# A change to a kernel

A Trainium2 kernel in Tile for eight cores. Each change is traced through the code before it is run; then its result is given, and at the end why.

## The inputs

From the reference program:

~~~python
D_MODEL = 1024
BATCH = 1
SEQ = 512
DEPTH = 2
CHUNK = 64
N_MIXERS = 2
N_LAYERS_A = (DEPTH + 1) // 2
N_LAYERS_B = DEPTH // 2
A_HEADS = 8
A_HEAD_DIM = 64
A_V_DIM = 2 * A_HEAD_DIM
Q_BLOCK = 128
T5_BUCKETS = 32
T5_MAX_DIST = 1024
B_HEADS = 16
B_HEAD_DIM = D_MODEL // B_HEADS
LEFT_CHUNKS = 8
BAND = (LEFT_CHUNKS + 1) * CHUNK
MAX_REL = 256
N_EXPERTS = 16
N_GROUPS = 4
E_PER_GROUP = N_EXPERTS // N_GROUPS
TOPK_GROUPS = 1
TOP_K = 2
D_FF_EXPERT = 512
NORM_EPS = 1e-6
NEG_INF = -1e30
kernel_name = "hybrid_diffattn_chunkattn_grouped_moe"
_drawn_inputs = setup_float32
def setup_float32(seed: int = 0) -> dict:
    key = jax.random.key(0)
    ks = jax.random.split(key, 24)
    D, F, E = D_MODEL, D_FF_EXPERT, N_EXPERTS
    nrm = lambda k, shape, s: jax.random.normal(k, shape, jnp.float32) * s
    gain = lambda k, shape: 1.0 + 0.02 * jax.random.normal(k, shape, jnp.float32)
    return {
        "x": nrm(ks[0], (BATCH, SEQ, D), 1.0),
        "c": nrm(ks[1], (BATCH, D), 1.0),
        "ada_w": nrm(ks[2], (DEPTH, D, 6 * D), 0.5 * D ** -0.5),
        "ada_b": nrm(ks[3], (DEPTH, 6 * D), 0.01),
        "norm_mix_g": gain(ks[4], (DEPTH, D)),
        "norm_ffn_g": gain(ks[5], (DEPTH, D)),
        "t5_bias": nrm(ks[6], (T5_BUCKETS, A_HEADS), 0.2),
        "a_w_qkv": nrm(ks[7], (N_LAYERS_A, D, 3 * D), D ** -0.5),
        "a_q_gain": gain(ks[8], (N_LAYERS_A, A_HEAD_DIM)),
        "a_k_gain": gain(ks[9], (N_LAYERS_A, A_HEAD_DIM)),
        "a_lambda": nrm(ks[10], (N_LAYERS_A, 4, A_HEAD_DIM), 0.1),
        "a_subln_g": gain(ks[11], (N_LAYERS_A, A_V_DIM)),
        "a_w_o": nrm(ks[12], (N_LAYERS_A, D, D), D ** -0.5),
        "b_w_qkv": nrm(ks[13], (N_LAYERS_B, D, 3 * D), D ** -0.5),
        "b_q_gain": gain(ks[14], (N_LAYERS_B, B_HEAD_DIM)),
        "b_k_gain": gain(ks[15], (N_LAYERS_B, B_HEAD_DIM)),
        "b_rel_bias": nrm(ks[16], (N_LAYERS_B, B_HEADS, 2 * MAX_REL + 1), 0.2),
        "b_w_o": nrm(ks[17], (N_LAYERS_B, D, D), D ** -0.5),
        "router_w": nrm(ks[18], (D, E), D ** -0.5),
        "router_bias": nrm(ks[19], (E,), 0.01),
        "moe_w_gate": nrm(ks[20], (DEPTH, E, D, F), D ** -0.5),
        "moe_w_up": nrm(ks[21], (DEPTH, E, D, F), D ** -0.5),
        "moe_w_down": nrm(ks[22], (DEPTH, E, F, D), F ** -0.5),
    }
def setup_float32(seed=0):
    import zlib
    import numpy as np
    out = dict(_drawn_inputs(seed))
    spreads = {}
    factors = {'norm_mix_g': 4.612,
     'a_q_gain': 7.605,
     'a_k_gain': 5.93,
     'a_subln_g': 3.519,
     'b_q_gain': 8.0,
     'b_k_gain': 8.0,
     'b_rel_bias': 4.97}
    for name, (base, spread) in spreads.items():
        noise = np.random.default_rng([zlib.crc32(name.encode()), seed]).standard_normal(out[name].shape)
        drawn = base * np.exp(spread * noise) if base else spread * noise
        out[name] = __import__('jax').numpy.asarray(drawn.astype(out[name].dtype))
    for name, factor in factors.items():
        out[name] = (out[name] * factor).astype(out[name].dtype)
    return out
def setup_inputs():
    return {k: jnp.asarray(v).astype(jnp.bfloat16) for k, v in setup_float32(0).items()}
~~~

## The kernel

This version passes the check below. Parts that the changes do not touch are left out, as marked.

~~~python
import math
import numpy as np
import ml_dtypes
import concourse.bass as bass
from concourse import mybir
ACT = mybir.ActivationFunctionType
ALU = mybir.AluOpType
AX = mybir.AxisListType
BF = mybir.dt.bfloat16
FH = mybir.dt.float16
FR = mybir.dt.float32r
F32 = mybir.dt.float32
G = [list(range(8))]
EPS = 1e-6
NEG = -1e30
ALLAX = ("core_a", "core_b", "hbm")
def input_shard_spec():
    return {
        "t5_bias": (None, ALLAX),
        "b_rel_bias": (None, ALLAX, None),
        "a_w_o": (None, None, "hbm"),
        "b_w_o": (None, None, "hbm"),
        "moe_w_gate": (None, ALLAX, None, None),
        "moe_w_up": (None, ALLAX, None, None),
        "moe_w_down": (None, ALLAX, None, None),
    }
def _bucket(rel):
    ret = 16 if rel > 0 else 0
    n = abs(rel)
    if n < 8:
        return ret + n
    large = 8 + int(np.float32(math.log(n / 8.0)) / np.float32(math.log(128.0)) * 8)
    return ret + min(large, 15)
def kernel(tc, ins, outs):
    nc = tc.nc
    out = outs[0]
    ins = {k: v[tuple(slice(None) for _ in v.shape)] for k, v in ins.items()}
    V, S, PE, GP, SP = nc.vector, nc.scalar, nc.tensor, nc.gpsimd, nc.sync
# ... lines 39 to 41 left out
    iota = np.tile(np.arange(1, 129, dtype=np.float32)[None], (128, 1))
# ... lines 43 to 61 left out
    r8_d = nc.inline_tensor(r8, name="rows8")
    pid = SP.partition_id()
    vecA_d = nc.dram_tensor("vecA_d", (1, 640), BF)
    vecB_d = nc.dram_tensor("vecB_d", (2, 640), BF)
    import contextlib
    with contextlib.ExitStack() as st:
        wp = st.enter_context(tc.tile_pool(name="weights", bufs=1))
        cp = st.enter_context(tc.tile_pool(name="consts", bufs=1))
        act = st.enter_context(tc.tile_pool(name="acts", bufs=1))
        work = st.enter_context(tc.tile_pool(name="work", bufs=2))
        small = st.enter_context(tc.tile_pool(name="small", bufs=4))
        ps = st.enter_context(tc.tile_pool(name="ps", bufs=1, space=bass.MemoryType.PSUM))
        def P1(name="one", dt=F32):
            return ps.tile([128, 512] if dt == F32 else [128, 1024], dt, tag="one", bufs=8, name=name)
        PEO = lambda: tc.manual_schedule(engines={mybir.EngineType.PE})
        def after(*instrs):
            es = contextlib.ExitStack()
            for x_ in instrs:
                es.enter_context(tc.issue_after(x_.ins))
            return es
        epst = cp.tile([128, 1], F32, name="epst")
        V.memset(epst[:], EPS)
# ... lines 84 to 86 left out
        cT = cp.tile([128, 8], BF, name="cT")
        SP.dma_start(out=cT[:], in_=ins["c"][0, :].rearrange("(p t) -> p t", t=8))
        adasrc = [ins["ada_w"][L].rearrange("(p t) n -> p t n", t=8) for L in range(2)]
        adaA = wp.tile([128, 8, 256], BF, tag="ada0", name="adaA")
        for m in range(2):
            SP.dma_start(out=adaA[:, :, m * 128:(m + 1) * 128], in_=adasrc[0][:, :, bass.ds(pid * 128 + m * 1024, 128)])
        def XH(shape, dt, name):
            return act.tile(shape, dt, tag="xh", bufs=4, name=name)
        xall0 = [XH([128, 2, 1024], BF, f"xall0_{i}") for i in range(2)]
        xsrc = ins["x"][0].rearrange("(b p) d -> p b d", p=128)
        wqkv = [wp.tile([128, 8, 384], BF, name=f"wqkv{L}") for L in range(2)]
        big = []
        hold = []
        def bdma(o, i):
            ins_ = SP.dma_start(out=o, in_=i)
            if len(big) >= 3:
                tc.add_manual_dep(ins_.ins, big[-3], mybir.DependencyInfo(mybir.DependencyClass.Sync, mybir.DependencyReason.DATA),
                                  reason="throttle")
            if hold:
                tc.add_manual_dep(ins_.ins, hold[0], mybir.DependencyInfo(mybir.DependencyClass.Sync, mybir.DependencyReason.DATA),
                                  reason="hold")
            big.append(ins_.ins.name)
            return ins_
        def load_qkv(L, f, ss_=(0, 1, 2)):
            src = ins[["a_w_qkv", "b_w_qkv"][L]][0].rearrange("(t p) n -> p t n", p=128)
            for s in ss_:
                f(wqkv[L][:, :, s * 128:(s + 1) * 128], src[:, :, bass.ds(pid * 128 + s * 1024, 128)])
        for i in range(2):
            SP.dma_start(out=xall0[i][:], in_=xsrc[:, 2 * i:2 * i + 2, :])
        load_qkv(0, lambda o, i: SP.dma_start(out=o, in_=i), (0, 1))
        vecs = cp.tile([44, 128], BF, name="vecs")
        vecg = cp.tile([5, 128], BF, name="vecg")
        S.dma_start(out=vecs[32:34, :], in_=ins["ada_b"][0, :].rearrange("(m q) -> m q", q=1024)[0:2, bass.ds(apid * 128, 128)])
        S.dma_start(out=vecs[0:16, :], in_=ins["norm_mix_g"].rearrange("l (t q) -> (l t) q", q=128))
        S.dma_start(out=vecs[16:32, :], in_=ins["norm_ffn_g"].rearrange("l (t q) -> (l t) q", q=128))
        S.dma_start(out=vecs[34:38, :], in_=ins["ada_b"][0, bass.ds(apid * 512 + 2048, 512)].rearrange("(j q) -> j q", q=128))
        S.dma_start(out=vecs[38:44, :], in_=ins["ada_b"][1, bass.ds(apid * 768, 768)].rearrange("(j q) -> j q", q=128))
        cbf = cp.tile([128, 7, 128], FH, name="cbft")
        GP.dma_start(out=cbf[:].rearrange("p a b -> p (a b)"), in_=cbf_d[:, :])
        ident, J, tri_t, blko, ones, ones128, iota_t = [cbf[:, i, :] for i in range(7)]
        identb = cp.tile([128, 128], BF, name="identb")
        V.tensor_copy(identb[:], ident)
        vdum = cp.tile([128, 1], FH, name="vdum")
        V.tensor_copy(vdum[:], iota_t[:, bass.ds(vpid, 1)])
        for i, nme in enumerate(["a_q_gain", "a_k_gain", "b_q_gain", "b_k_gain"]):
            GP.dma_start(out=vecg[i:i + 1, :].rearrange("a (r q) -> a r q", r=2),
                         in_=ins[nme][:, :].unsqueeze(1).to_broadcast([1, 2, 64]))
        GP.dma_start(out=vecg[4:5, :], in_=ins["a_subln_g"][:, :])
        t5 = cp.tile([32, 1], BF, name="t5")
        GP.dma_start(out=t5[:], in_=ins["t5_bias"][:, :])
        t5oh = cp.tile([32, 640], BF, name="t5oh_t")
        GP.dma_start(out=t5oh[:], in_=oh_d[:, :])
        vB = cp.tile([2, 640], BF, name="vB")
        GP.dma_start(out=vB[:, 255:640], in_=ins["b_rel_bias"][0, :, 0:385])
        r8t = cp.tile([8, 641], F32, name="r8t")
        GP.dma_start(out=r8t[:], in_=r8_d[:, :])
        ctab = cp.tile([128, 34], F32, name="ctab")
        lamt = cp.tile([128, 256], BF, name="lamt")
        rwb = cp.tile([128, 8, 16], BF, name="rwb")
        rbb = cp.tile([128, 16], BF, name="rbb")
        xres = act.tile([128, 512], BF, name="xres")
        def loads_small():
            SP.dma_start(out=ctab[:], in_=tab_d[bass.ds(pid, 1), :].to_broadcast([128, 34]))
            SP.dma_start(out=lamt[:], in_=ins["a_lambda"].rearrange("a l d -> a (l d)").to_broadcast([128, 256]))
            SP.dma_start(out=rwb[:], in_=ins["router_w"].rearrange("(t p) e -> p t e", p=128))
            SP.dma_start(out=rbb[:], in_=ins["router_bias"].unsqueeze(0).to_broadcast([128, 16]))
            SP.dma_start(out=xres[:], in_=ins["x"][0][bass.ds((pid // 2) * 128, 128), bass.ds((pid % 2) * 512, 512)])
        wo = [wp.tile([128, 8, 512], BF, name=f"wo{L}") for L in range(2)]
        def load_wo(L):
            src = ins[["a_w_o", "b_w_o"][L]][0].rearrange("(t p) n -> p t n", p=128)
            for h in range(2):
                bdma(wo[L][:, 4 * h:4 * h + 4, :], src[:, 4 * h:4 * h + 4, :])
        wg, wu, wd = [[], []], [[], []], [[], []]
        def load_moe(L):
            for e in range(2):
                wg[L].append(wp.tile([128, 8, 512], BF, tag=f"wg{e}", name=f"wg{L}{e}"))
                wu[L].append(wp.tile([128, 8, 512], BF, tag=(f"ada{e}" if L else f"wu0{e}"), name=f"wu{L}{e}"))
                wd[L].append(wp.tile([128, 4, 1024], BF, tag=f"wd{e}", name=f"wd{L}{e}"))
# ... lines 165 to 173 left out
        def loads_rest():
            adaB = wp.tile([128, 8, 512], BF, tag="ada1", name="adaB")
            for h in range(2):
                bdma(adaB[:, 4 * h:4 * h + 4, :], adasrc[0][:, 4 * h:4 * h + 4, bass.ds(pid * 512 + 2048, 512)])
            load_wo(0)
            load_moe(0)
            ada1 = wp.tile([128, 8, 768], BF, tag="ada0", name="ada1")
            for h in range(4):
                bdma(ada1[:, 2 * h:2 * h + 2, :], adasrc[1][:, 2 * h:2 * h + 2, bass.ds(pid * 768, 768)])
            load_qkv(1, bdma)
            load_wo(1)
            return adaB, ada1
        AGP = dict(repeat="R p f -> S p R f")
        A2P = dict(rearrange="R p S f -> S p R f")
        class coll:
            def __init__(self, *outs_):
                self.outs = outs_
            def __enter__(self):
                self.cm = tc.collective(replica_groups=G, shared_outs=[o for o in self.outs], sems=len(self.outs))
                self.cc = self.cm.__enter__()
                self.inc = {}
                return self
            def send(self, k, i, kw):
                self.inc[k] = self.cc.remote_dma_broadcast_einops(self.outs[k], i, remote_sem=self.cc.sems[k], **kw)
            def get(self, k):
                self.cc.wait_inc(self.cc.sems[k], self.inc[k], acquire=[self.outs[k]])
            def __exit__(self, *a):
                return self.cm.__exit__(*a)
        def AG(o, i, kw=AGP):
            with coll(o) as c_:
                c_.send(0, i, kw)
                c_.get(0)
        def A2A(o, i):
            AG(o, i, A2P)
        c32 = cp.tile([128, 8], F32, name="c32")
        V.tensor_copy(c32[:], cT[:])
        th = cp.tile([128, 8], F32, name="cth")
        S.activation(th[:], c32[:], ACT.Exp, scale=-1.0)
        silu = cp.tile([128, 8, 2], BF, name="siluc")
# ... lines 213 to 217 left out
        identf = cp.tile([128, 128], F32, name="identf")
        V.tensor_copy(identf[:], ident)
        vt = cp.tile([128, 44], F32, name="vtf")
        vg = cp.tile([128, 5], F32, name="vgf")
        def vec_T(dst, src, n):
            vp_ = P1("vt", BF)
            PE.transpose(vp_[:, 0:n], src[:], identb[0:n, 0:n])
            V.tensor_copy(dst[:], vp_[:, 0:n])
        def last(eng):
            return next(type("I", (), {"ins": i_}) for i_ in reversed(nc.cur_bb.bb.instructions) if i_.engine == eng.engine)
        def ada_mm(w, n, brow, name, pre=None):
            mp = P1("modps")
            for j in range(n):
                for t in range(8):
                    PE.matmul(mp[:, 2 * j:2 * j + 2], lhsT=w[:, t, j * 128:(j + 1) * 128], rhs=silu[:, t, :],
                              start=(t == 0), stop=(t == 7))
            if pre:
                pre(last(PE))
            mm = cp.tile([128, n], F32, name=name)
            V.tensor_reduce(mm[:], mp[:, 0:2 * n].rearrange("p (j s) -> p j s", s=2), AX.X, ALU.add)
            V.tensor_tensor(mm[:], mm[:], vt[:, brow:brow + n], ALU.add)
            ma = cp.tile([128, 8, n], F32, name=name + "all")
            AG(ma[:], mm[:])
            return ma
        def sync_dep(a, b):
            tc.add_manual_dep(a.ins, b.ins.name, mybir.DependencyInfo(mybir.DependencyClass.Sync, mybir.DependencyReason.DATA),
                              reason="order")
        def warm(n, pin=None, rhs=None, lhsT=None):
            wt = P1("warm")
            for k in range(n):
                mm = PE.matmul(wt[:], lhsT=identb[:] if lhsT is None else lhsT, rhs=wo[0][:, 0, :] if rhs is None else rhs,
                               start=True, stop=True)
                if k == 0 and pin is not None:
                    sync_dep(mm, pin)
        class M:
            pass
        MD = [M(), M()]
        def mods_mix(L, sh, sc):
            o = MD[L]
            o.sh1 = sh
            o.A1 = cp.tile([128, 8], F32, name=f"A1_{L}")
            V.scalar_tensor_tensor(o.A1[:], sc, 1.0, vt[:, 8 * L:8 * L + 8], ALU.add, ALU.mult)
        def mods_ffn(L, g1, sh2, sc2, g2):
            o = MD[L]
            o.sh2 = sh2
            o.A2 = cp.tile([128, 8], F32, name=f"A2_{L}")
            V.scalar_tensor_tensor(o.A2[:], sc2, 1.0, vt[:, 16 + 8 * L:24 + 8 * L], ALU.add, ALU.mult)
            def sel(src, name):
                r = cp.tile([128, 4], F32, name=name)
                V.tensor_scalar(r[:], src[:, 0:4], s0, None, ALU.mult)
                V.scalar_tensor_tensor(r[:], src[:, 4:8], s1, r[:], ALU.mult, ALU.add)
                return r
            rows = []
            for nm, src in (("g1", g1), ("g2", g2)):
                gs = sel(src, f"{nm}s{L}")
                dg = work.tile([128, 4, 128], FH, tag="b512", bufs=6, name="gdiag")
# ... lines 274 to 277 left out
                row = cp.tile([128, 512], F32, tag=f"{nm}row", name=f"{nm}row{L}")
# ... lines 279 to 282 left out
            Arw = cp.tile([128, 4, 16], F32, name=f"Arw{L}")
            V.tensor_tensor(Arw[:], rwsel[:], A2s[:].unsqueeze(2).to_broadcast([128, 4, 16]), ALU.mult)
            o.Ahl = cp.tile([128, 4, 2, 16], FH, name=f"Ahl{L}")
            V.tensor_copy(o.Ahl[:, :, 0, :], Arw[:])
            V.tensor_tensor(o.Ahl[:, :, 1, :], Arw[:], o.Ahl[:, :, 0, :], ALU.subtract)
            shl = cp.tile([128, 2, 8], FH, name=f"shl{L}")
# ... lines 289 to 295 left out
            o.off = cp.tile([128, 16], F32, name=f"off{L}")
            V.tensor_copy(o.off[:], op[:, 0:16])
        def pow_(o, i):
            S.activation(o, i, ACT.Ln, bias=epst[:])
            S.activation(o, o, ACT.Exp, scale=-0.5)
        blkr = cp.tile([128, 128], FR, name="blkr")
        V.tensor_copy(blkr[:], blko)
        ones128r = cp.tile([128, 128], FR, name="ones128r")
        V.tensor_copy(ones128r[:], ones128)
        def prep_tiles(L):
            o = MD[L]
            o.whi = act.tile([128, 8, 384], FH, tag="whi", name="whi")
            o.qsh = act.tile([8, 256], FR, tag="qsh", name="qsh")
            o.vsh = act.tile([128, 128], F32, tag="vsh", name="vsh")
        def prep_w(L):
            o, w = MD[L], wqkv[L]
            o.wlo = act.tile([128, 8, 256], FH, tag="xg", name="wlo") if L == 0 else None
            for t in range(8):
                if t % 2:
                    S.activation(o.whi[:, t, 0:256], w[:, t, 0:256], ACT.Copy, scale=o.A1[:, t:t + 1])
                else:
                    V.tensor_scalar(o.whi[:, t, 0:256], w[:, t, 0:256], o.A1[:, t:t + 1], None, ALU.mult)
            for t in range(8):
                if L and t % 2:
                    V.tensor_scalar(o.whi[:, t, 256:384], w[:, t, 256:384], o.A1[:, t:t + 1], None, ALU.mult)
                else:
                    S.activation(o.whi[:, t, 256:384], w[:, t, 256:384], ACT.Copy, scale=o.A1[:, t:t + 1])
            if L == 0:
                for t in range(8):
                    V.scalar_tensor_tensor(o.wlo[:, t, :], w[:, t, 0:256], o.A1[:, t:t + 1], o.whi[:, t, 0:256],
                                           ALU.mult, ALU.subtract)
        def prep_sh(L):
            o, w = MD[L], wqkv[L]
            shb = small.tile([128, 8], FH, tag="shbq", name="shbq")
            V.tensor_copy(shb[:], o.sh1)
            sp = P1("shps")
            for t in range(8):
                PE.matmul(sp[:, 0:384], lhsT=shb[:, t:t + 1].to_broadcast([128, 128]), rhs=w[:, t, :], start=(t == 0), stop=(t == 7))
            V.tensor_scalar(o.qsh[:], sp[0:8, 0:256], r8t[:, 640:641], None, ALU.mult)
            V.tensor_copy(o.vsh[:], sp[:, 256:384])
        def stats(ms):
            lnv = small.tile([128, 4], F32, tag="lnv", name="lnv")
            S.activation(lnv[:], ms, ACT.Ln, bias=epst[:])
            se = small.tile([128, 2, 4], F32, tag="se", name="se")
            S.activation(se[:, 0, :], lnv[:], ACT.Exp, scale=0.5)
            V.tensor_scalar(se[:, 1, :], ms, EPS, EPS, ALU.add, ALU.mult)
            rstd = small.tile([128, 4], F32, tag="rstdc", name="rstdc")
            S.activation(rstd[:], lnv[:], ACT.Exp, scale=-0.5)
            rp = P1("rowps")
            PE.matmul(rp[0:8, 0:128], lhsT=se[:].rearrange("p k b -> p (k b)"), rhs=identf[:], start=True, stop=True)
            rows = act.tile([8, 4, 128], FR, tag="rows", name="rows")
            V.tensor_tensor(rows[:], rp[0:8, 0:128].unsqueeze(1).to_broadcast([8, 4, 128]),
                            r8t[:, 0:512].rearrange("p (b f) -> p b f", b=4), ALU.mult)
            return rstd, rows[:].rearrange("p b f -> p (b f)")
        def qkv(L, xT, torder, ms, side=None, st_after=()):
            o = MD[L]
            qps = [P1("qps"), P1("kps")]
            vpb = [P1("vps0"), P1("vps1")]
            v = act.tile([128, 4, 128], FH, tag="v", name="v")
            nrm = []
            for g in range(2):
# ... lines 357 to 362 left out
                if g == 0:
                    with after(*st_after):
                        rstd, rows = stats(ms)
            if L == 0:
                prep_sh(0)
            def vproj(b):
                vp = vpb[b // 2][:, (b % 2) * 128:(b % 2) * 128 + 128]
                for t in torder:
                    PE.matmul(vp, lhsT=xT(t, b), rhs=o.whi[:, t, 256:384], start=(t == torder[0]), stop=(t == torder[-1]))
            def fin(s):
                if L == 0:
                    for t in torder:
                        PE.matmul(qps[s][:], lhsT=o.wlo[:, t, s * 128:(s + 1) * 128], rhs=xT(t), start=False, stop=False)
                PE.matmul(qps[s][:], lhsT=o.qsh[:, s * 128:(s + 1) * 128], rhs=rows, start=False, stop=True)
                sq = work.tile([128, 512], FR, tag="f512", bufs=4, name="sq")
                S.activation(sq[:], qps[s][:], ACT.Square)
                return sq
            def norm(s, sq):
                sp = P1("ssps")
                PE.matmul(sp[:], lhsT=blkr[:], rhs=sq[:], start=True, stop=False)
                PE.matmul(sp[:], lhsT=ones8r[:], rhs=rows, start=False, stop=True)
                rs = work.tile([128, 512], F32, tag="f512", bufs=4, name="rs")
                S.activation(rs[:], sp[:], ACT.Ln)
                S.activation(rs[:], rs[:], ACT.Exp, scale=-0.5)
                qn = act.tile([128, 512], F32 if L == 0 else FH, tag=f"qn{s}", name=f"qn{s}")
                V.scalar_tensor_tensor(qn[:], qps[s][:], (qg[L][:], kg[L])[s], rs[:], ALU.mult, ALU.mult)
                nrm.append(qn)
# ... lines 390 to 404 left out
        def attention(L, qn, kn, v):
            o2 = act.tile([128, 4, 2, 128], FH, tag="o2", name="o2")
            op = P1("oTps")
            ST = {}
            def score(i):
                K = (i + 1) * 128
                nmax = small.tile([128, 2], F32, tag="nmax", name="nmax")
                p = work.tile([128, 2, 512], FH, tag="p", bufs=3, name="p")
                sums = small.tile([128, 2], F32, tag="sums", name="sums")
                dg = work.tile([128, 2, 128], FH, tag="pdiag", bufs=4, name="pdiag")
                r = small.tile([128, 2], F32, tag="rr", name="rr")
# ... lines 416 to 429 left out
            NM = 1 if L == 0 else 2
            def A(i):
                K = (i + 1) * 128
                p, dg = ST[i]
                aTs = []
                for n in range(NM):
# ... lines 436 to 440 left out
                    aT = work.tile([128, 512], FH, tag="b512", bufs=6, name="aT")
# ... lines 442 to 447 left out
            def B(i):
# ... lines 449 to 457 left out
                if L == 0:
                    sq = work.tile([128, 128], FR, tag="sqi", bufs=2, name="sqi")
# ... lines 460 to 464 left out
            def C(i):
                if L:
                    return
                oi = op[:, i * 128:(i + 1) * 128]
                sp = P1("ssps")
                PE.matmul(sp[:, 0:128], lhsT=ones128r[:], rhs=ST[i][:], start=True, stop=True)
                rs = work.tile([128, 128], F32, tag="rsi", bufs=2, name="rsi")
                pow_(rs[:], sp[:, 0:128])
                V.scalar_tensor_tensor(o2[:, i, 0, :], oi, sub[:], rs[:], ALU.mult, ALU.mult)
                V.tensor_copy(o2[:, i, 1, :], o2[:, i, 0, :])
# ... lines 475 to 500 left out
            oall = act.tile([128, 8, 128], FH, tag="oall", name="oall")
            A2A(oall[:], o2[:].rearrange("p b h f -> p (b h) f"))
            return oall
        def proj(L, oall, xr):
            o = MD[L]
            x2 = act.tile([128, 512], F32, tag="x2f", name="x2f")
            x2b = act.tile([128, 2, 256], FH, tag="x2b", name="x2b")
            pk = small.tile([128, 17], F32, tag="pk", name="pk")
            hls = []
            yp2 = [P1(f"yps{c}") for c in range(2)]
            for c in range(2):
                for h in range(8):
                    PE.matmul(yp2[c][:, 0:256], lhsT=oall[:, h, :], rhs=wo[L][:, h, c * 256:c * 256 + 256], start=(h == 0), stop=(h == 7))
            for c in range(2):
                cs = slice(c * 256, c * 256 + 256)
                yp = yp2[c]
                tmp = work.tile([128, 256], F32, tag="f512", bufs=4, name="xtmp")
                V.tensor_tensor(tmp[:], yp[:, 0:256], o.g1row[:, cs], ALU.mult)
                V.tensor_tensor(x2[:, cs], tmp[:], xr[:, cs], ALU.add)
                tp = P1("x2tps")
                for j in range(2):
                    PE.transpose(tp[:, j * 128:(j + 1) * 128], x2[:, c * 256 + j * 128:c * 256 + (j + 1) * 128], identf[:])
                hl = work.tile([128, 2, 2, 128], FH, tag="b512", bufs=6, name="x2hl")
                S.copy(hl[:, 0, :, :].rearrange("p a b -> p (a b)"), tp[:, 0:256])
                V.tensor_tensor(hl[:, 1, :, :].rearrange("p a b -> p (a b)"), tp[:, 0:256],
                                hl[:, 0, :, :].rearrange("p a b -> p (a b)"), ALU.subtract)
                hls.append(hl)
                S.copy(x2b[:, c, :], x2[:, cs])
            jnk = work.tile([128, 512], BF, tag="b512", bufs=6, name="jnk")
            S.activation(jnk[:], x2[:], ACT.Square, scale=1 / 32.0, accum_out=pk[:, 16:17])
            lp_ = P1("lgps")
            for c in range(2):
                for j in range(2):
                    J_ = 2 * c + j
                    PE.matmul(lp_[:, 0:32], lhsT=hls[c][:, 0, j, :], rhs=o.Ahl[:, J_, :, :].rearrange("p a b -> p (a b)"),
                              start=(J_ == 0), stop=False, skip_group_check=True)
                    PE.matmul(lp_[:, 0:16], lhsT=hls[c][:, 1, j, :], rhs=o.Ahl[:, J_, 0, :],
                              start=False, stop=(J_ == 3), skip_group_check=True)
            V.tensor_reduce(pk[:, 0:16], lp_[:, 0:32].rearrange("p (s e) -> p e s", s=2), AX.X, ALU.add)
            warm(8)
            pka = small.tile([128, 8, 17], F32, tag="pka", bufs=1, name="pka")
            x2all = [XH([128, 8, 256], FH, f"x2all{c}") for c in range(2)]
            with coll(pka[:], x2all[0][:], x2all[1][:]) as c_:
                c_.send(0, pk[:], AGP)
                c_.send(1, x2b[:, 0, :], AGP)
                c_.send(2, x2b[:, 1, :], AGP)
                for k in range(3):
                    c_.get(k)
            return x2, x2all, pka
        def route(L, pka):
            o = MD[L]
            def T(shape, name, dt=F32):
                return small.tile(shape, dt, tag=name, bufs=1, name=name)
            pv = pka[:].rearrange("p (b h) c -> p b h c", h=2)
            lg = T([128, 4, 17], "lg")
            warm(5, V.tensor_tensor(lg[:], pv[:, :, 0, :], pv[:, :, 1, :], ALU.add))
            rstd = T([128, 4], "rstd")
            pow_(rstd[:], lg[:, :, 16])
            z = T([128, 4, 16], "z")
            V.tensor_tensor(z[:], lg[:, :, 0:16], rstd[:].unsqueeze(2).to_broadcast([128, 4, 16]), ALU.mult)
            V.scalar_tensor_tensor(z[:], z[:], -80.0, o.off[:].unsqueeze(1).to_broadcast([128, 4, 16]), ALU.max, ALU.add)
            S.activation(z[:], z[:], ACT.Exp, scale=-1.0)
# ... lines 563 to 565 left out
            nrstd = T([128, 4], "nrstd")
            V.tensor_scalar(nrstd[:], rstd[:], -1.0, None, ALU.mult)
            sel = T([128, 4, 16], "sel")
            V.tensor_tensor(sel[:], sco[:], rb[:].unsqueeze(1).to_broadcast([128, 4, 16]), ALU.add)
# ... lines 570 to 602 left out
            V.reciprocal(den[:], den[:])
            gsel = T([128, 4, 2], "gsel")
            V.tensor_tensor(gsel[:], wv[:, :, bass.ds(vpid * 2, 2)], den[:].unsqueeze(2).to_broadcast([128, 4, 2]), ALU.mult)
            pp = P1("posps")
            ppv = pp[:, 0:8].rearrange("p (b e) -> p b e", e=2)
            for b in range(4):
                for b2 in range(b + 1):
                    PE.matmul(ppv[:, b, :], lhsT=(tri_t if b2 == b else ones), rhs=mk[:, b2, :], start=(b2 == 0), stop=(b2 == b))
            for b in range(4):
                PE.matmul(pp[:, 8:10], lhsT=ones, rhs=mk[:, b, :], start=(b == 0), stop=(b == 3))
            warm(4)
            posm = T([128, 4, 2], "posm")
            V.tensor_tensor(posm[:], ppv, mk[:], ALU.mult)
            o.cnt = T([128, 1], "cnt", mybir.dt.int32)
            V.tensor_reduce(o.cnt[:], pp[:, 8:10], AX.X, ALU.max)
            return (rstd, nrstd), gsel, posm
        TORD = (0, 1, 4, 5, 2, 3, 6, 7)
        def moe(L, x2all, rstd, gsel, posm):
            o = MD[L]
            rstd, nrstd = rstd
            def onehot(P, posm):
                for b in range(4):
                    for e in range(2):
                        if b * 2 + e >= 6:
                            ta = work.tile([128, 128], FH, tag="rsi", bufs=2, name="ohabs")
                            S.activation(ta[:], iota_t, ACT.Abs, scale=-1.0, bias=posm[:, b, e:e + 1])
                            S.activation(P[:, b, e, :], ta[:], ACT.Relu, scale=nrstd[:, b:b + 1], bias=rstd[:, b:b + 1])
                        else:
                            V.tensor_scalar(P[:, b, e, :], iota_t, posm[:, b, e:e + 1], rstd[:, b:b + 1], ALU.is_equal, ALU.mult)
            def slots(P, posm, eng, scr=None):
                Pg = act.tile([128, 4, 2, 128], FH, tag="E", name="Pg")[:] if scr is None else scr[1]
                Gm = act.tile([128, 2, 4, 128], FH, tag="Gm", name="Gm")[:] if scr is None else scr[2]
                xg = act.tile([128, 8, 256], FH, tag="xg", name="xg")
                for n, t in enumerate(TORD):
                    if n % 2 == 0:
                        gp = P1("gps")
                    src = gp[:, (n % 2) * 256:(n % 2) * 256 + 256]
                    c = (t % 4) // 2
                    for b in range(4):
                        PE.matmul(src, lhsT=x2all[c][:, 2 * b + t // 4, (t % 2) * 128:(t % 2) * 128 + 128],
                                  rhs=P[:, b, :, :].rearrange("p e s -> p (e s)"), start=(b == 0), stop=(b == 3))
                    if n % 2 == 1:
                        V.tensor_scalar(xg[:, t, :], src, o.A2[:, t:t + 1], o.sh2[:, t:t + 1], ALU.mult, ALU.add)
                    else:
                        S.activation(xg[:, t, :], src, ACT.Identity, bias=o.sh2[:, t:t + 1], scale=o.A2[:, t:t + 1])
                for b in range(4):
                    for e in range(2):
                        eng.tensor_scalar(Pg[:, b, e, :], iota_t, posm[:, b, e:e + 1], gsel[:, b, e:e + 1], ALU.is_equal, ALU.mult)
                o.xg_done = last(V)
                def ffmm(w, e):
                    fp = P1("ffn")
                    for f in range(4):
                        for t in TORD:
                            PE.matmul(fp[:, f * 128:(f + 1) * 128], lhsT=w[e][:, t, f * 128:(f + 1) * 128],
                                      rhs=xg[:, t, e * 128:(e + 1) * 128], start=(t == 0), stop=(t == 7))
                    return fp
                sg = []
                for e in range(2):
                    gp = ffmm(wg[L], e)
                    th_ = work.tile([128, 512], F32, tag="f512", bufs=4, name="thh")
# ... lines 663 to 667 left out
                    sg.append(th_)
                with after(last(PE)):
                    gtp = P1("gtps", FH)
                    for e in range(2):
                        for b in range(4):
                            PE.transpose(gtp[:, (e * 4 + b) * 128:(e * 4 + b + 1) * 128], Pg[:, b, e, :], ident)
                V.tensor_copy(Gm.rearrange("p e b s -> p (e b s)"), gtp[:])
                hes = []
                for e in range(2):
                    up = ffmm(wu[L], e)
                    he = work.tile([128, 4, 128], FH, tag="b512", bufs=6, name="he")
# ... lines 679 to 681 left out
                for e in range(2):
                    he = hes[e]
                    y = work.tile([128, 2, 512], FH, tag="p", bufs=3, name="y")
                    for h in range(2):
# ... lines 686 to 689 left out
                        if h:
                            S.copy(y[:, 1, :], yp[:])
                        else:
                            V.tensor_copy(y[:, 0, :], yp[:])
                    ys.append(y)
                for c in range(2):
                    for b in range(4):
                        sp_ = P1("scat")
                        for h in range(2):
                            for e in range(2):
                                PE.matmul(sp_[:, h * 256:(h + 1) * 256], lhsT=Gm[:, e, b, :], rhs=ys[e][:, h, c * 256:(c + 1) * 256],
                                          start=(e == 0), stop=(e == 1))
                        o_ = part[c][:, 2 * b:2 * b + 2, :].rearrange("p h f -> p (h f)")
                        if scr is not None:
                            V.tensor_tensor(o_, sp_[:], o_, ALU.add)
                        elif b % 2:
                            S.copy(o_, sp_[:])
                        else:
                            V.tensor_copy(o_, sp_[:])
                o.scat_done = last(PE)
            P0 = act.tile([128, 4, 2, 128], FH, tag="P", name="P")
            onehot(P0, posm)
            nmax = nc.values_load(o.cnt[0:1, 0:1], min_val=0, max_val=512,
                                  skip_runtime_bounds_check_because="a count of at most 512 tokens")
            part = [act.tile([128, 8, 256], FH, tag=f"part{c}", name=f"part{c}") for c in range(2)]
            if L == 0:
                mods_mix(1, mC[:, 0:8], mC[:, 8:16])
                prep_tiles(1)
            with tc.If(nmax > 128, preferred_fallthrough_block=False) as cmp:
                slots(P0, posm, GP)
                s1_, s2_ = XH([128, 2, 1024], FH, "ovP"), XH([128, 1024], FH, "ovG")
                P, Pg = [s1_[:, u, :].rearrange("p (b e s) -> p b e s", b=4, e=2) for u in range(2)]
                Gm = s2_[:].rearrange("p (e b s) -> p e b s", b=4, e=2)
                pk_ = small.tile([128, 4, 2], F32, tag="posk", bufs=1, name="posk")
                V.tensor_copy(pk_[:], posm[:])
                with tc.For_i(1, (nmax + 127) // 128, 1):
                    V.tensor_scalar(pk_[:], pk_[:], -128.0, None, ALU.add)
                    onehot(P, pk_)
                    slots(P, pk_, V, (P, Pg, Gm))
                if L == 0:
                    prep_w(1)
                    prep_sh(1)
            with cmp.Else():
                slots(P0, posm, GP)
                if L == 0:
                    with after(o.xg_done):
                        prep_w(1)
                    with after(o.scat_done):
                        prep_sh(1)
            return part
        def reduce_mm(rec):
            zps = []
            for c in range(2):
                zp = P1("zps")
                for r in range(8):
                    PE.matmul(zp[:, 0:256], lhsT=ident, rhs=rec[c][:, r, :], start=(r == 0), stop=(r == 7))
                zps.append(zp)
            return zps
        def reduce_c(L, zp, c):
            o = MD[L]
            tmp = work.tile([128, 256], F32, tag="f512", bufs=4, name="xtmp")
            V.tensor_tensor(tmp[:], zp[:, 0:256], o.g2row[:, c * 256:(c + 1) * 256], ALU.mult)
            return tmp
        def startup(mmA):
            vec_T(vt, vecs, 44)
# ... lines 755 to 757 left out
        vA = cp.tile([1, 640], BF, name="vA")
# ... lines 759 to 761 left out
        V.tensor_copy(vB[:, 0:255], vB[:, 255:256].to_broadcast([2, 255]))
        xT0 = [XH([128, 4, 512], BF, f"xT0_{i}") for i in range(2)]
        for t2 in range(4):
            tp = P1("xtps", BF)
            for b in range(4):
                for k in range(2):
                    t = 2 * t2 + k
                    PE.transpose(tp[:, k * 512 + b * 128:k * 512 + (b + 1) * 128],
                                 xall0[b // 2][:, b % 2, t * 128:(t + 1) * 128], identb[:])
            if t2 == 0:
                d_ = []
                load_qkv(0, lambda o, i: d_.append(SP.dma_start(out=o, in_=i)), (2,))
                sync_dep(d_[0], last(PE))
                with after(d_[0]):
                    loads_small()
            dst = xT0[t2 // 2][:, 2 * (t2 % 2):2 * (t2 % 2) + 2, :].rearrange("p a f -> p (a f)")
            if t2 % 2:
                S.copy(dst, tp[:])
            else:
                V.tensor_copy(dst, tp[:])
        def xTa(t, b=None):
            v_ = xT0[t // 4]
            return v_[:, t % 4, :] if b is None else v_[:, t % 4, b * 128:(b + 1) * 128]
        warm(3, rhs=xT0[0][:, 2, :])
        prep_tiles(0)
        prep_w(0)
        whi_done = last(V)
        xt_done = last(S)
        SP.dma_start(out=vecA_d[:, :], in_=vA[:])
        SP.dma_start(out=vecB_d[:, :], in_=vB[:])
        def toep(name, d, row):
            b = cp.tile([128, 512], BF, name=name)
            base = d[row:row + 1, 0:640]
            SP.dma_start(out=b[:], in_=bass.AP(base.tensor, base.offset, [[1, 128], [1, 512]]))
            GP.memset(b[64:128, 448:512], NEG)
            return b
        btA = toep("btA", vecA_d, 0)
        bias = [[btA, btA], [toep("btB0", vecB_d, 0), toep("btB1", vecB_d, 1)]]
        ss = cp.tile([128, 4], F32, name="ss0")
        with after(xt_done):
            for b in range(4):
                jnk = work.tile([128, 1024], BF, tag="p", bufs=3, name="jnk0")
                S.activation(jnk[:], xall0[b // 2][:, b % 2, :], ACT.Square, scale=1 / 32.0, accum_out=ss[:, b:b + 1])
        st0 = after(whi_done)
        st0.__enter__()
        vec_T(vg, vecg, 5)
        ones8r = cp.tile([8, 128], FR, name="ones8r")
        V.tensor_copy(ones8r[:], r8t[:, 512:640])
        qg = [cp.tile([128, 1], F32, name=f"qg{L}") for L in range(2)]
        for L in range(2):
            V.tensor_scalar(qg[L][:], vg[:, 2 * L:2 * L + 1], 0.125, None, ALU.mult)
        kg = [vg[:, 1:2], vg[:, 3:4]]
        sub = cp.tile([128, 1], F32, name="sub")
        V.tensor_scalar(sub[:], vg[:, 4:5], 0.8, None, ALU.mult)
        lp = cp.tile([128, 2, 64], F32, name="lp")
        lv = lamt[:].rearrange("p (a b d) -> p a b d", a=2, b=2)
        V.tensor_tensor(lp[:], lv[:, :, 0, :], lv[:, :, 1, :], ALU.mult)
        ls = cp.tile([128, 2], F32, name="ls")
        V.tensor_reduce(ls[:], lp[:], AX.X, ALU.add)
        S.activation(ls[:], ls[:], ACT.Exp)
        nlam = cp.tile([128, 1], F32, name="nlam")
# ... lines 823 to 826 left out
        with after(whi_done):
            rw = cp.tile([128, 8, 16], F32, name="rw")
            V.tensor_copy(rw[:], rwb[:])
            rb = cp.tile([128, 16], F32, name="rb")
            V.tensor_copy(rb[:], rbb[:])
            s0, s1 = ctab[:, 0:1], ctab[:, 1:2]
            rwsel = cp.tile([128, 4, 16], F32, name="rwsel")
# ... lines 834 to 836 left out
        qn, kn, v = qkv(0, xTa, tuple(range(8)), ss[:],
                        lambda: mods_ffn(0, mB[:, 0:8], mB[:, 8:16], mB[:, 16:24], mB[:, 24:32]), (whi_done,))
        oall = attention(0, qn, kn, v)
        with after(last(V)):
            maC = ada_mm(ada1, 6, 38, "mod1")
        mC = maC[:].rearrange("p r j -> p (r j)")
        x2, x2all, pka = proj(0, oall, xres)
        rstd, gsel, posm = route(0, pka)
        part = moe(0, x2all, rstd, gsel, posm)
        x3 = act.tile([128, 512], F32, tag="x3f", name="x3f")
        x3b = act.tile([128, 2, 256], FH, tag="x3b", name="x3b")
        rec = [XH([128, 8, 256], FH, f"rec{c}") for c in range(2)]
        x3T = act.tile([128, 2, 256], FH, tag="x3T", name="x3T")
        sk = small.tile([128, 1], F32, tag="sk", name="sk")
        ska = small.tile([128, 8, 1], F32, tag="ska", name="ska")
        xT1 = [XH([128, 8, 256], FH, f"xT1_{c}") for c in range(2)]
        with coll(rec[0][:], rec[1][:], xT1[0][:], ska[:], xT1[1][:]) as c_:
            for c in range(2):
                c_.send(c, part[c][:], A2P)
            for c in range(2):
                c_.get(c)
            with PEO():
                zps = reduce_mm(rec)
                for c in range(2):
                    cs = slice(c * 256, (c + 1) * 256)
# ... lines 862 to 867 left out
                    V.tensor_copy(x3T[:, c, :], tp[:, 0:256])
                    c_.send(2 * c + 2, x3T[:, c, :], AGP)
            jnk = work.tile([128, 512], BF, tag="b512", bufs=6, name="jnk")
            S.activation(jnk[:], x3[:], ACT.Square, scale=1 / 32.0, accum_out=sk[:])
            c_.send(3, sk[:], AGP)
            for k in range(2, 5):
                c_.get(k)
        ms1 = small.tile([128, 4], F32, tag="ms1", name="ms1")
        skv = ska[:].rearrange("p (b h) c -> p b (h c)", h=2)
        V.tensor_tensor(ms1[:], skv[:, :, 0], skv[:, :, 1], ALU.add)
        def xTb(t, b=None):
            v_ = xT1[(t % 4) // 2][:].rearrange("p (b h) (j f) -> p b h j f", h=2, j=2)
            if b is None:
                return v_[:, :, t // 4, t % 2, :]
            return v_[:, b, t // 4, t % 2, :]
        qn, kn, v = qkv(1, xTb, TORD, ms1[:],
                        lambda: mods_ffn(1, mC[:, 16:24], mC[:, 24:32], mC[:, 32:40], mC[:, 40:48]))
        oall = attention(1, qn, kn, v)
        x2, x2all, pka = proj(1, oall, x3)
        rstd, gsel, posm = route(1, pka)
        part = moe(1, x2all, rstd, gsel, posm)
        xo = act.tile([128, 2, 256], BF, tag="x3b", name="xo")
        rec = [XH([128, 8, 256], FH, f"rec{c}") for c in range(2)]
        oa = [XH([128, 8, 256], BF, f"oa{c}") for c in range(2)]
        with coll(rec[0][:], rec[1][:], oa[0][:], oa[1][:]) as c_:
            for c in range(2):
                c_.send(c, part[c][:], A2P)
            for c in range(2):
                c_.get(c)
            zps = reduce_mm(rec)
            for c in range(2):
                tmp = reduce_c(1, zps[c], c)
                V.tensor_tensor(xo[:, c, :], tmp[:], x2[:, c * 256:(c + 1) * 256], ALU.add)
                c_.send(2 + c, xo[:, c, :], AGP)
            for c in range(2):
                c_.get(2 + c)
        osrc = out[0].rearrange("(b p) (h c f) -> p b h c f", p=128, h=2, c=2)
        for c in range(2):
            for h in range(2):
                (SP, S)[h].dma_start(out=osrc[:, :, h, c, :], in_=oa[c][:].rearrange("p (b h) f -> p b h f", h=2)[:, :, h, :])
~~~

## The check

Each version is built for the chip and then run in the instruction-level simulator with its race detector on. The run must end, and the outputs must be finite and agree with the reference within bounds. A version can fail by a data race, a semaphore race, a deadlock, NaN or inf, wrong values, a read of memory that it has not written, or a refusal by the build. The simulator fills memory that was never written with NaN and refuses most reads of bytes that still belong to an earlier tile. Tile gives a tile its slot at its first write; tiles of one tag take their slots in the order in which the code first writes them, while other ready work may be reordered; a deadlock over slots is found when the kernel is built.

## Change 1, to the kernel above

~~~diff
--- before.py
+++ after.py
@@ -151,7 +151,8 @@
             SP.dma_start(out=rwb[:], in_=ins["router_w"].rearrange("(t p) e -> p t e", p=128))
             SP.dma_start(out=rbb[:], in_=ins["router_bias"].unsqueeze(0).to_broadcast([128, 16]))
             SP.dma_start(out=xres[:], in_=ins["x"][0][bass.ds((pid // 2) * 128, 128), bass.ds((pid % 2) * 512, 512)])
-        wo = [wp.tile([128, 8, 512], BF, name=f"wo{L}") for L in range(2)]
+        wo = [wp.tile([128, 8, 512], BF, tag=f"wo{L}", name=f"wo{L}") for L in range(2)]
+        filler = [wo[0]]
         def load_wo(L):
             src = ins[["a_w_o", "b_w_o"][L]][0].rearrange("(t p) n -> p t n", p=128)
             for h in range(2):
@@ -188,7 +189,10 @@
         class coll:
             def __init__(self, *outs_):
                 self.outs = outs_
+            cc = None
             def __enter__(self):
+                if self.cc:
+                    return self
                 self.cm = tc.collective(replica_groups=G, shared_outs=[o for o in self.outs], sems=len(self.outs))
                 self.cc = self.cm.__enter__()
                 self.inc = {}
@@ -245,7 +249,7 @@
         def warm(n, pin=None, rhs=None, lhsT=None):
             wt = P1("warm")
             for k in range(n):
-                mm = PE.matmul(wt[:], lhsT=identb[:] if lhsT is None else lhsT, rhs=wo[0][:, 0, :] if rhs is None else rhs,
+                mm = PE.matmul(wt[:], lhsT=identb[:] if lhsT is None else lhsT, rhs=filler[0][:, 0, :] if rhs is None else rhs,
                                start=True, stop=True)
                 if k == 0 and pin is not None:
                     sync_dep(mm, pin)
@@ -617,7 +621,7 @@
             V.tensor_reduce(o.cnt[:], pp[:, 8:10], AX.X, ALU.max)
             return (rstd, nrstd), gsel, posm
         TORD = (0, 1, 4, 5, 2, 3, 6, 7)
-        def moe(L, x2all, rstd, gsel, posm):
+        def moe(L, x2all, rstd, gsel, posm, outs_):
             o = MD[L]
             rstd, nrstd = rstd
             def onehot(P, posm):
@@ -629,7 +633,7 @@
                             S.activation(P[:, b, e, :], ta[:], ACT.Relu, scale=nrstd[:, b:b + 1], bias=rstd[:, b:b + 1])
                         else:
                             V.tensor_scalar(P[:, b, e, :], iota_t, posm[:, b, e:e + 1], rstd[:, b:b + 1], ALU.is_equal, ALU.mult)
-            def slots(P, posm, eng, scr=None):
+            def slots(P, posm, eng, scr=None, done=None):
                 Pg = act.tile([128, 4, 2, 128], FH, tag="E", name="Pg")[:] if scr is None else scr[1]
                 Gm = act.tile([128, 2, 4, 128], FH, tag="Gm", name="Gm")[:] if scr is None else scr[2]
                 xg = act.tile([128, 8, 256], FH, tag="xg", name="xg")
@@ -706,6 +710,8 @@
                             S.copy(o_, sp_[:])
                         else:
                             V.tensor_copy(o_, sp_[:])
+                    if done:
+                        done(c)
                 o.scat_done = last(PE)
             P0 = act.tile([128, 4, 2, 128], FH, tag="P", name="P")
             onehot(P0, posm)
@@ -715,28 +721,33 @@
             if L == 0:
                 mods_mix(1, mC[:, 0:8], mC[:, 8:16])
                 prep_tiles(1)
+            cblk = coll(*outs_)
+            c_ = cblk.__enter__()
+            def send(c):
+                c_.send(c, part[c][:], A2P)
             with tc.If(nmax > 128, preferred_fallthrough_block=False) as cmp:
                 slots(P0, posm, GP)
-                s1_, s2_ = XH([128, 2, 1024], FH, "ovP"), XH([128, 1024], FH, "ovG")
-                P, Pg = [s1_[:, u, :].rearrange("p (b e s) -> p b e s", b=4, e=2) for u in range(2)]
-                Gm = s2_[:].rearrange("p (e b s) -> p e b s", b=4, e=2)
+                P, Pg, Gm = [act.tile([128, 1024], FH, tag=tg, name=f"ov{tg}")[:].rearrange("p (a b s) -> p a b s", a=a, b=8 // a)
+                             for tg, a in (("o2", 4), ("oall", 4), ("qn0", 2))]
                 pk_ = small.tile([128, 4, 2], F32, tag="posk", bufs=1, name="posk")
                 V.tensor_copy(pk_[:], posm[:])
                 with tc.For_i(1, (nmax + 127) // 128, 1):
                     V.tensor_scalar(pk_[:], pk_[:], -128.0, None, ALU.add)
                     onehot(P, pk_)
                     slots(P, pk_, V, (P, Pg, Gm))
+                for c in range(2):
+                    send(c)
                 if L == 0:
                     prep_w(1)
                     prep_sh(1)
             with cmp.Else():
-                slots(P0, posm, GP)
+                slots(P0, posm, GP, done=send)
                 if L == 0:
                     with after(o.xg_done):
                         prep_w(1)
                     with after(o.scat_done):
                         prep_sh(1)
-            return part
+            return cblk
         def reduce_mm(rec):
             zps = []
             for c in range(2):
@@ -841,18 +852,17 @@
             maC = ada_mm(ada1, 6, 38, "mod1")
         mC = maC[:].rearrange("p r j -> p (r j)")
         x2, x2all, pka = proj(0, oall, xres)
+        filler[0] = wo[1]
         rstd, gsel, posm = route(0, pka)
-        part = moe(0, x2all, rstd, gsel, posm)
         x3 = act.tile([128, 512], F32, tag="x3f", name="x3f")
         x3b = act.tile([128, 2, 256], FH, tag="x3b", name="x3b")
         rec = [XH([128, 8, 256], FH, f"rec{c}") for c in range(2)]
         x3T = act.tile([128, 2, 256], FH, tag="x3T", name="x3T")
         sk = small.tile([128, 1], F32, tag="sk", name="sk")
         ska = small.tile([128, 8, 1], F32, tag="ska", name="ska")
-        xT1 = [XH([128, 8, 256], FH, f"xT1_{c}") for c in range(2)]
-        with coll(rec[0][:], rec[1][:], xT1[0][:], ska[:], xT1[1][:]) as c_:
-            for c in range(2):
-                c_.send(c, part[c][:], A2P)
+        xT1b = wp.tile([128, 2, 8, 256], FH, tag="wo0", name="xT1")
+        xT1 = [xT1b[:, c] for c in range(2)]
+        with moe(0, x2all, rstd, gsel, posm, (rec[0][:], rec[1][:], xT1[0], ska[:], xT1[1])) as c_:
             for c in range(2):
                 c_.get(c)
             with PEO():
@@ -876,7 +886,7 @@
         skv = ska[:].rearrange("p (b h) c -> p b (h c)", h=2)
         V.tensor_tensor(ms1[:], skv[:, :, 0], skv[:, :, 1], ALU.add)
         def xTb(t, b=None):
-            v_ = xT1[(t % 4) // 2][:].rearrange("p (b h) (j f) -> p b h j f", h=2, j=2)
+            v_ = xT1[(t % 4) // 2].rearrange("p (b h) (j f) -> p b h j f", h=2, j=2)
             if b is None:
                 return v_[:, :, t // 4, t % 2, :]
             return v_[:, b, t // 4, t % 2, :]
@@ -885,13 +895,11 @@
         oall = attention(1, qn, kn, v)
         x2, x2all, pka = proj(1, oall, x3)
         rstd, gsel, posm = route(1, pka)
-        part = moe(1, x2all, rstd, gsel, posm)
         xo = act.tile([128, 2, 256], BF, tag="x3b", name="xo")
         rec = [XH([128, 8, 256], FH, f"rec{c}") for c in range(2)]
-        oa = [XH([128, 8, 256], BF, f"oa{c}") for c in range(2)]
-        with coll(rec[0][:], rec[1][:], oa[0][:], oa[1][:]) as c_:
-            for c in range(2):
-                c_.send(c, part[c][:], A2P)
+        oab = wp.tile([128, 2, 8, 256], BF, tag="wo0", name="oa")
+        oa = [oab[:, c] for c in range(2)]
+        with moe(1, x2all, rstd, gsel, posm, (rec[0][:], rec[1][:], oa[0], oa[1])) as c_:
             for c in range(2):
                 c_.get(c)
             zps = reduce_mm(rec)
@@ -904,4 +912,4 @@
         osrc = out[0].rearrange("(b p) (h c f) -> p b h c f", p=128, h=2, c=2)
         for c in range(2):
             for h in range(2):
-                (SP, S)[h].dma_start(out=osrc[:, :, h, c, :], in_=oa[c][:].rearrange("p (b h) f -> p b h f", h=2)[:, :, h, :])
+                (SP, S)[h].dma_start(out=osrc[:, :, h, c, :], in_=oa[c].rearrange("p (b h) f -> p b h f", h=2)[:, :, h, :])
~~~

### Trace

1. The diff, in order.
 - `wo` gets explicit tags `wo0`/`wo1`. `filler` is a one-entry list that holds `wo[0]`.
 - `coll` gets a class attribute `cc = None`, and a second `__enter__` returns self.
 - `warm` streams `filler[0]` instead of `wo[0]`.
 - `moe` takes `outs_`; `slots` takes `done`, called after each half c.
 - The collective opens before the `tc.If`. Both branches send `part[c]`.
 - The overflow tiles move from tag `xh` to tags `o2`, `oall`, `qn0`.
 - `moe` returns the open block. `filler[0] = wo[1]` is set after `proj(0)`.
 - `xT1` and `oa` become halves of a tile with tag `wo0`. `xTb` and the output DMAs drop a `[:]`.

2. Tag `wo0`, pool `wp`, bufs=1. `wo[0]` is 8·512·2 = 8192 bytes per partition. `xT1b` and `oab` are each 2·8·256·2 = 8192. The slot does not grow, and `xh` keeps 4 slots, so no space sum is needed.

3. Who still reads `wo[0]` when `xT1b` takes the slot? The printed readers are `wo[L][:, h, ...]` in `proj(0)` and `warm`. `warm(8)` inside `proj(0)` still sees `filler[0]` = `wo[0]`, and it is traced before `xT1b` exists. After `filler[0] = wo[1]`, the `warm(5, ...)` and `warm(4)` of `route(0)` read `wo[1]`, as do all later ones. A later read of `wo[0]` would therefore need a direct use of it in unseen lines; none is printed.

4. Is `wo[1]` written before `route(0)` reads it? `loads_rest` ends with `load_wo(1)`, which writes both 4-row halves by `bdma`. `ada1`, which it returns, is used before `proj(0)`, so the call precedes `route(0)` in program order. Tile then puts a wait from the DMA to the matmul. Could that DMA wait on something after `route(0)`? Its printed waits are `big[-3]`, an earlier DMA, and `hold[0]`, whose setting is left out. The printed lines show no cycle.

5. `xh` slots, in first-write order: xall0 in 0,1; xT0 in 2,3; x2all in 0,1; rec in 2,3. The second layer repeats x2all in 0,1 and rec in 2,3. The first rec needs xT0 free, and its last printed readers are in `qkv(0)`, long finished. Layer 1 x2all needs the readers in `slots` of layer 0 done; they sit in the If, which precedes. Layer 1 rec needs `reduce_mm(rec)` done, and that precedes `qkv(1)`. Every predecessor is earlier code, so there is no slot cycle.

6. The early opening raises a question: a fast peer in its Else branch may write this core's `rec` while this core still runs its If branch. In the old layout ovP and ovG occupied `xh` slots. Now the branch allocates nothing from `xh`, and rec holds 2,3 while x2all holds 0,1. Apart from its sends into `rec`, the branch writes, among others, xg, part, Pg, Gm and the ov tiles, and none of the tiles it writes otherwise is rec, `xT1b` or ska. The tag change keeps the two sets apart.

7. Overflow tiles: 1024 fp16 is 2048 bytes. `o2` is 4·2·128·2 = 2048 and `oall` is 8·128·2 = 2048. `qn0` is 512 fp32 = 2048 in layer 0; the layer 1 tile is 1024 and the slot takes the maximum. The views are (4,2,128) for P, (4,2,128) for Pg and (2,4,128) for Gm. They match `P[:, b, e, :]`, `Pg[:, b, e, :]` and `Gm[:, e, b, :]`, and 4·2·128 = 1024.

8. Are those three slots free? `o2` is read by the A2A send, whose arrival feeds `proj`. `oall` is read by `proj` matmuls. `qn0` is consumed by attention, partly left out. All precede `route`, and the release dependencies order the new writes after the old reads. In layer 1 peers write `oall` remotely, but that collective opens inside `attention(1)`, after this core's If, with `oall` among its `shared_outs`. Peers get that tile only through that opening.

9. Run the overflow loop. With nmax=128 the Else runs. With nmax=200, (200+127)//128 = 2, so `For_i(1, 2)` makes one trip: `pk_` drops by 128, `onehot` writes P, and `slots` writes Pg and Gm, then adds into `part`. With 512 there are three trips, 1 to 3. The tiles are rewritten before use in each. `done` is None in these calls, so nothing is sent from a half-summed `part`. The sends follow the loop, and they read `part` after the vector adds by Tile's read-after-write tracking.

10. Else: `slots(P0, posm, GP, done=send)` calls `done(0)` after the four blocks b=0..3 of c=0, when `part[0]` is complete, and `done(1)` after c=1. The copies into `part[0]` on Scalar and Vector are traced first, so the DMA waits for them. Later writes go to `part[1]` only. `o.scat_done = last(PE)` still finds the last scatter matmul if the send adds no PE instruction.

11. Semaphore counts. The trace calls `send(0)` and `send(1)` twice, once per branch, but one core runs exactly one branch. `self.inc[k]` is overwritten by the Else trace with the increment of the same shape and `A2P` pattern. So `get(c)` waits for one send's increment from each source, whichever branch a peer takes. Semaphores 0..4 remain one per output, so rec and xT1 arrivals cannot meet each other's wait.

12. Could branches be unbalanced between cores? A core in the If sends after its loop, and a core in the Else sends mid-scatter; both send k=0 then k=1, and neither branch contains a `get`. The ready handshake is opened before the If on every core, so no peer's opening depends on which branch it takes. How the builder places the ready waits over two branches is not printed, and the Trainium skill does not say.

13. The `coll` object: the first `__enter__` finds `cc` None and opens. `with moe(...) as c_` calls it again, finds `cc` set and returns self. `__exit__` closes `cm` once. Layer 1 makes a new object. Indices: layer 0 outputs are rec0, rec1, xT1[0], ska, xT1[1]. The sends `2*c+2` hit 2 and 4, and `sk` hits 3. Layer 1 sends 2 and 3 hit the two `oa` halves.

14. The halves: `xT1b[:, c]` is [128, 8, 256], contiguous per partition, with partition in dim 0. `rearrange("p (b h) (j f) -> ...")` gives 4·2 and 2·128, as before. `x3T` is fp16 into fp16, and `xo` is bf16 into bf16 `oab`. `oab` needs `xT1b` free; its last printed readers are the `qkv(1)` projections, before `moe(1)`. The final DMAs read `oa` after `get(2)` and `get(3)`.

15. `x3`, `x3b`, `xo`, `x3T` and `sk` are only declared earlier. Tile gives their slots at first write, so holding them across the If costs nothing.

16. Weighing: no certain fault appears. The riskiest new access is a peer's write into `rec` while this core runs the overflow branch; `("o2", 4), ("oall", 4), ("qn0", 2)` closes it by taking the overflow tiles out of `xh`. Next is `xT1b` over `wo[0]`, closed by `filler[0] = wo[1]`. The residual doubt is the builder's treatment of sends inside conditional blocks of an open collective. The forecast is a pass.

Verdict before the run: it passes the check (chance of passing: 70 in 100).

### Result

The version passed the check.

## Why change 1 passed

A near version deadlocked:

~~~text
concourse.bass_interp.DeadlockException: Deadlock detected!
Tile xT1_0_1008 (needed by I-1037, InstRemoteDMABroadcastHostgenTriggerAnt from kernel.py::196) is waiting for a slot of tag 'xh' of pool 'acts' (bufs=4); all of that tag's slots are held by rec0_1003, rec1_1004, x2all0_902, x2all1_903.
Tile xT1_1_1009 (needed by I-1037, InstRemoteDMABroadcastHostgenTriggerAnt from kernel.py::196) is waiting for a slot of tag 'xh' of pool 'acts' (bufs=4); all of that tag's slots are held by rec0_1003, rec1_1004, x2all0_902, x2all1_903.
If the tiles on a line above must be live at the same time, raise bufs= for their tag or give some of them another tag.
[cut]
~~~

From that version to this one (the hunks that bear on the fault; 2 others are left out):

~~~diff
--- before.py
+++ after.py
@@ -152,5 +152,6 @@
             SP.dma_start(out=rbb[:], in_=ins["router_bias"].unsqueeze(0).to_broadcast([128, 16]))
             SP.dma_start(out=xres[:], in_=ins["x"][0][bass.ds((pid // 2) * 128, 128), bass.ds((pid % 2) * 512, 512)])
-        wo = [wp.tile([128, 8, 512], BF, name=f"wo{L}") for L in range(2)]
+        wo = [wp.tile([128, 8, 512], BF, tag=f"wo{L}", name=f"wo{L}") for L in range(2)]
+        filler = [wo[0]]
         def load_wo(L):
             src = ins[["a_w_o", "b_w_o"][L]][0].rearrange("(t p) n -> p t n", p=128)
@@ -249,5 +250,5 @@
             wt = P1("warm")
             for k in range(n):
-                mm = PE.matmul(wt[:], lhsT=identb[:] if lhsT is None else lhsT, rhs=wo[0][:, 0, :] if rhs is None else rhs,
+                mm = PE.matmul(wt[:], lhsT=identb[:] if lhsT is None else lhsT, rhs=filler[0][:, 0, :] if rhs is None else rhs,
                                start=True, stop=True)
                 if k == 0 and pin is not None:
@@ -727,7 +728,6 @@
             with tc.If(nmax > 128, preferred_fallthrough_block=False) as cmp:
                 slots(P0, posm, GP)
-                s1_, s2_ = XH([128, 2, 1024], FH, "ovP"), XH([128, 1024], FH, "ovG")
-                P, Pg = [s1_[:, u, :].rearrange("p (b e s) -> p b e s", b=4, e=2) for u in range(2)]
-                Gm = s2_[:].rearrange("p (e b s) -> p e b s", b=4, e=2)
+                P, Pg, Gm = [act.tile([128, 1024], FH, tag=tg, name=f"ov{tg}")[:].rearrange("p (a b s) -> p a b s", a=a, b=8 // a)
+                             for tg, a in (("o2", 4), ("oall", 4), ("qn0", 2))]
                 pk_ = small.tile([128, 4, 2], F32, tag="posk", bufs=1, name="posk")
                 V.tensor_copy(pk_[:], posm[:])
@@ -853,4 +853,5 @@
         mC = maC[:].rearrange("p r j -> p (r j)")
         x2, x2all, pka = proj(0, oall, xres)
+        filler[0] = wo[1]
         rstd, gsel, posm = route(0, pka)
         x3 = act.tile([128, 512], F32, tag="x3f", name="x3f")
@@ -860,6 +861,7 @@
         sk = small.tile([128, 1], F32, tag="sk", name="sk")
         ska = small.tile([128, 8, 1], F32, tag="ska", name="ska")
-        xT1 = [XH([128, 8, 256], FH, f"xT1_{c}") for c in range(2)]
-        with moe(0, x2all, rstd, gsel, posm, (rec[0][:], rec[1][:], xT1[0][:], ska[:], xT1[1][:])) as c_:
+        xT1b = wp.tile([128, 2, 8, 256], FH, tag="wo0", name="xT1")
+        xT1 = [xT1b[:, c] for c in range(2)]
+        with moe(0, x2all, rstd, gsel, posm, (rec[0][:], rec[1][:], xT1[0], ska[:], xT1[1])) as c_:
             for c in range(2):
                 c_.get(c)
@@ -896,6 +898,7 @@
         xo = act.tile([128, 2, 256], BF, tag="x3b", name="xo")
         rec = [XH([128, 8, 256], FH, f"rec{c}") for c in range(2)]
-        oa = [XH([128, 8, 256], BF, f"oa{c}") for c in range(2)]
-        with moe(1, x2all, rstd, gsel, posm, (rec[0][:], rec[1][:], oa[0][:], oa[1][:])) as c_:
+        oab = wp.tile([128, 2, 8, 256], BF, tag="wo0", name="oa")
+        oa = [oab[:, c] for c in range(2)]
+        with moe(1, x2all, rstd, gsel, posm, (rec[0][:], rec[1][:], oa[0], oa[1])) as c_:
             for c in range(2):
                 c_.get(c)
~~~

The riskiest place is the opening of the collective, now before `tc.If`. The message puts the near version's wait on `I-1037`, from kernel.py::196. Counting from the hunk header, that is most likely `self.cc = self.cm.__enter__()`. So the opening itself needs a slot for every tile in `shared_outs`; this rule comes from the message.

At that point `x2all0` and `x2all1` are still live, since `slots` reads them inside the arms that follow. With `rec0` and `rec1` they fill the four slots of `xh`, and the near version's `xT1_0` and `xT1_1` needed two more. The opening waited for readers that come after it.

Here `xT1b = wp.tile([128, 2, 8, 256], FH, tag="wo0", name="xT1")` removes those two, and `oab` does the same in layer 1, leaving exactly four in `xh`. The overflow tiles move to `o2`, `oall` and `qn0`; left in `xh` they would likely have lacked slots too (not run).

`wo0` is free by then: `proj(0)` is the last printed user of `wo[0]`, and `filler[0] = wo[1]` turns later `warm` calls, such as the one in `proj(1)`, away from it. Without that line they would likely hold the slot past the opening (not run).

On a chip. No chip run of this version is shown, and a pass in the simulator leaves that open.

The trace in hindsight. Steps 3 and 5 decided it, recounting `wo0` and `xh`. The account is incomplete: no step says that the opening claims slots for all `shared_outs` at once, and step 16 ranks a peer's write into `rec` during overflow first, whereas the near run broke on six tiles for four `xh` slots. Step 6 treats the old `ovP` and `ovG` as overlap with `rec`; Tile would likely have found a slot deadlock there instead. Step 4 rests on left-out lines for `hold[0]` and step 12 leaves the builder's handling of arms open. The pass settles that the build accepts sends in both arms. It does not test how the join counts, since neither arm contains a `get`; each core sends each k once, whichever arm it takes, so step 11's count holds. Only its wording is loose: `get(c)` itself runs nothing, and the wait falls on this core's later reads and writes of `rec`.

To carry over. When a collective is opened earlier, count per tag every tile in its `shared_outs` together with the tiles still read after the opening, and check that the last reader of any reused slot, fillers included, comes before it.
